# Reordering of the per-step script in the odd layer's combined projection and attention phase

A Trainium2 kernel in raw Bass, reviewed for correctness before it was run.

## The reference

~~~python
import math
import jax, jax.numpy as jnp
from jax import lax
import numpy as np
D_MODEL = 1024
BATCH = 1
SEQ = 256
DEPTH = 2
GRID_W = 64
CTX_LEN = 256
N_EVEN = (DEPTH + 1) // 2
N_ODD = DEPTH // 2
D_FF = 4 * D_MODEL
NORM_EPS = 1e-6
NEG_INF = -1e30
FNET_GROUPS = 8
FNET_GROUP_W = 64
FNET_W = FNET_GROUPS * FNET_GROUP_W
SSD_HEAD_DIM = 64
SSD_HEADS = 24
SSD_GROUPS = 4
SSD_HPG = SSD_HEADS // SSD_GROUPS
SSD_STATE = 128
SSD_INNER = SSD_HEADS * SSD_HEAD_DIM
SSD_CONV_DIM = SSD_INNER + 2 * SSD_GROUPS * SSD_STATE
SSD_CONV_W = 5
SSD_CHUNK = 128
EVEN_IN = FNET_W + SSD_INNER + SSD_CONV_DIM + 2 * SSD_HEADS
EVEN_MIX = FNET_W + SSD_INNER
HEAD_DIM = 64
WIN_Q_HEADS = 8
WIN_KV_HEADS = 2
WIN_GQA = WIN_Q_HEADS // WIN_KV_HEADS
WIN_RADIUS = 128
WIN_BLOCK = 128
NA_HEADS = 8
NA_ROWS = 8
NA_COLS = 16
ODD_IN = (WIN_Q_HEADS + 2 * WIN_KV_HEADS) * HEAD_DIM + 3 * NA_HEADS * HEAD_DIM
ODD_MIX = (WIN_Q_HEADS + NA_HEADS) * HEAD_DIM
ROPE_THETA = 10000.0
kernel_name = "hybrid_fourier_ssd_window_na_prefix_trunk"
def rms_norm(x, g):
    xf = x.astype(jnp.float32)
    y = xf * lax.rsqrt(jnp.mean(xf * xf, axis=-1, keepdims=True) + NORM_EPS)
    return (y * g.astype(jnp.float32)).astype(x.dtype)
def modulate(x, shift, scale):
    return x * (1 + scale) + shift
def sq_relu_mlp(x, w1, w2):
    return jnp.square(jax.nn.relu(x @ w1)) @ w2
def axial_rope_tables(n_tokens):
    pos = jnp.arange(n_tokens)
    row = (pos // GRID_W).astype(jnp.float32)
    col = (pos % GRID_W).astype(jnp.float32)
    n_freq = HEAD_DIM // 4
    inv = ROPE_THETA ** (-jnp.arange(n_freq, dtype=jnp.float32) / n_freq)
    ang = jnp.stack([row[:, None] * inv, col[:, None] * inv], axis=1)
    return jnp.cos(ang), jnp.sin(ang)
def apply_axial_rope(x, cos, sin):
    b, l, h, dh = x.shape
    xr = x.astype(jnp.float32).reshape(b, l, h, 2, 2, dh // 4)
    x1, x2 = xr[..., 0, :], xr[..., 1, :]
    cs, sn = cos[:, None], sin[:, None]
    out = jnp.stack([x1 * cs - x2 * sn, x2 * cs + x1 * sn], axis=-2)
    return out.reshape(b, l, h, dh).astype(x.dtype)
def centred_depthwise_conv(x, w, bias):
    k = w.shape[0]
    y = lax.conv_general_dilated(x, w[:, None, :].astype(x.dtype), window_strides=(1,),
                                 padding=[(k // 2, k // 2)], dimension_numbers=("NWC", "WIO", "NWC"),
                                 feature_group_count=x.shape[-1])
    return y + bias.astype(x.dtype)
def fourier_mix(u):
    b, l, _ = u.shape
    ug = u.astype(jnp.float32).reshape(b, l, FNET_GROUPS, FNET_GROUP_W)
    f = jnp.fft.fft2(ug, axes=(1, 3), norm="ortho")
    return jnp.real(f).reshape(b, l, FNET_W).astype(u.dtype)
def ssd_inputs(u_xbc, u_dt, conv_w, conv_b, dt_bias):
    b, l = u_xbc.shape[:2]
    xbc = jax.nn.silu(centred_depthwise_conv(u_xbc, conv_w, conv_b)).astype(jnp.float32)
    gn = SSD_GROUPS * SSD_STATE
    xs = xbc[..., :SSD_INNER].reshape(b, l, SSD_GROUPS, SSD_HPG, SSD_HEAD_DIM)
    bm = xbc[..., SSD_INNER:SSD_INNER + gn].reshape(b, l, SSD_GROUPS, SSD_STATE)
    cm = xbc[..., SSD_INNER + gn:].reshape(b, l, SSD_GROUPS, SSD_STATE)
    dt = jax.nn.softplus(u_dt.astype(jnp.float32).reshape(b, l, 2, SSD_GROUPS, SSD_HPG) + dt_bias)
    return xs, bm, cm, dt
def ssd_scan(xs, dt, a, bm, cm, h0):
    b, l = xs.shape[:2]
    nc, q = l // SSD_CHUNK, SSD_CHUNK
    xdt = (xs * dt[..., None]).reshape(b, nc, q, SSD_GROUPS, SSD_HPG, SSD_HEAD_DIM)
    a_cum = jnp.cumsum((dt * a).reshape(b, nc, q, SSD_GROUPS, SSD_HPG), axis=2)
    bc = bm.reshape(b, nc, q, SSD_GROUPS, SSD_STATE)
    cc = cm.reshape(b, nc, q, SSD_GROUPS, SSD_STATE)
    lower = jnp.tril(jnp.ones((q, q), dtype=bool))
    seg = a_cum[:, :, :, None] - a_cum[:, :, None, :]
    decay = jnp.exp(jnp.where(lower[:, :, None, None], seg, NEG_INF))
    cb = jnp.einsum("bclgn,bcsgn->bclsg", cc, bc)
    y_diag = jnp.einsum("bclsgr,bcsgrp->bclgrp", cb[..., None] * decay, xdt)
    decay_to_end = jnp.exp(a_cum[:, :, -1:] - a_cum)
    states = jnp.einsum("bcsgn,bcsgrp->bcgrpn", bc, xdt * decay_to_end[..., None])
    chunk_decay = jnp.exp(a_cum[:, :, -1])
    def carry_state(h, inp):
        s_c, d_c = inp
        return h * d_c[..., None, None] + s_c, h
    h_last, h_enter = lax.scan(carry_state, h0, (jnp.moveaxis(states, 1, 0), jnp.moveaxis(chunk_decay, 1, 0)))
    h_enter = jnp.moveaxis(h_enter, 0, 1)
    y_off = jnp.einsum("bclgn,bcgrpn->bclgrp", cc, h_enter) * jnp.exp(a_cum)[..., None]
    return (y_diag + y_off).reshape(b, l, SSD_GROUPS, SSD_HPG, SSD_HEAD_DIM), h_last
def bidir_ssd(xs, bm, cm, dt, a, h0_fwd, h0_bwd):
    y_f, h_f = ssd_scan(xs, dt[:, :, 0], a[0], bm, cm, h0_fwd)
    flip = lambda t: jnp.flip(t, axis=1)
    y_b, h_b = ssd_scan(flip(xs), flip(dt[:, :, 1]), a[1], flip(bm), flip(cm), h0_bwd)
    return y_f + flip(y_b), h_f, h_b
def ssd_output(y, xs, z, d_skip, norm_g):
    b, l = y.shape[:2]
    y = (y + d_skip[..., None] * xs).reshape(b, l, SSD_INNER) * jax.nn.silu(z.astype(jnp.float32))
    yg = y.reshape(b, l, SSD_GROUPS, SSD_INNER // SSD_GROUPS)
    yg = yg * lax.rsqrt(jnp.mean(yg * yg, axis=-1, keepdims=True) + NORM_EPS)
    return (yg.reshape(b, l, SSD_INNER) * norm_g.astype(jnp.float32)).astype(z.dtype)
def even_mixer(uc, ul, w_in, conv_w, conv_b, dt_bias, a_log, d_skip, ssd_norm_g, w_out, need_ctx):
    s1 = FNET_W
    s2 = s1 + SSD_INNER
    s3 = s2 + SSD_CONV_DIM
    fc, zc, xbcc, dtc = jnp.split(uc @ w_in, [s1, s2, s3], axis=-1)
    fl, zl, xbcl, dtl = jnp.split(ul @ w_in, [s1, s2, s3], axis=-1)
    a = -jnp.exp(a_log.astype(jnp.float32)).reshape(2, SSD_GROUPS, SSD_HPG)
    dtb = dt_bias.astype(jnp.float32).reshape(2, SSD_GROUPS, SSD_HPG)
    dsk = d_skip.astype(jnp.float32).reshape(SSD_GROUPS, SSD_HPG)
    xs_c, b_c, c_c, dt_c = ssd_inputs(xbcc, dtc, conv_w, conv_b, dtb)
    xs_l, b_l, c_l, dt_l = ssd_inputs(xbcl, dtl, conv_w, conv_b, dtb)
    h0 = jnp.zeros((uc.shape[0], SSD_GROUPS, SSD_HPG, SSD_HEAD_DIM, SSD_STATE), jnp.float32)
    y_c, h_f, h_b = bidir_ssd(xs_c, b_c, c_c, dt_c, a, h0, h0)
    y_l, _, _ = bidir_ssd(xs_l, b_l, c_l, dt_l, a, h_f, h_b)
    ol = jnp.concatenate([fourier_mix(fl), ssd_output(y_l, xs_l, zl, dsk, ssd_norm_g)], axis=-1) @ w_out
    oc = None
    if need_ctx:
        oc = jnp.concatenate([fourier_mix(fc), ssd_output(y_c, xs_c, zc, dsk, ssd_norm_g)], axis=-1) @ w_out
    return oc, ol
def context_attention(qc, kc, vc, sink):
    b, n = qc.shape[:2]
    s = jnp.einsum("bqhgd,bkhd->bhgqk", qc, kc).astype(jnp.float32) * (HEAD_DIM ** -0.5)
    if sink is not None:
        s_sink = jnp.broadcast_to(sink.astype(jnp.float32)[None, :, :, None, None], s.shape[:-1] + (1,))
        s = jnp.concatenate([s, s_sink], axis=-1)
    p = jax.nn.softmax(s, axis=-1)[..., :kc.shape[1]]
    o = jnp.einsum("bhgqk,bkhd->bqhgd", p.astype(vc.dtype), vc)
    return o.reshape(b, n, -1)
def window_attention(q, k, v, kc, vc, sink):
    b, l = q.shape[:2]
    nb = l // WIN_BLOCK
    n_ctx = kc.shape[1]
    qb = q.reshape(b, nb, WIN_BLOCK, WIN_KV_HEADS, WIN_GQA, HEAD_DIM)
    def band(t):
        tb = jnp.pad(t.reshape(b, nb, WIN_BLOCK, WIN_KV_HEADS, HEAD_DIM), ((0, 0), (1, 1), (0, 0), (0, 0), (0, 0)))
        return jnp.concatenate([tb[:, :-2], tb[:, 1:-1], tb[:, 2:]], axis=2)
    kb, vb = band(k), band(v)
    scale = HEAD_DIM ** -0.5
    s_loc = jnp.einsum("bnqhgd,bnshd->bnhgqs", qb, kb).astype(jnp.float32) * scale
    qpos = jnp.arange(nb)[:, None] * WIN_BLOCK + jnp.arange(WIN_BLOCK)[None]
    kpos = (jnp.arange(nb)[:, None] - 1) * WIN_BLOCK + jnp.arange(3 * WIN_BLOCK)[None]
    valid = ((jnp.abs(qpos[:, :, None] - kpos[:, None, :]) <= WIN_RADIUS)
             & (kpos[:, None, :] >= 0) & (kpos[:, None, :] < l))
    s_loc = jnp.where(valid[None, :, None, None], s_loc, NEG_INF)
    s_ctx = jnp.einsum("bnqhgd,bchd->bnhgqc", qb, kc).astype(jnp.float32) * scale
    s_sink = jnp.broadcast_to(sink.astype(jnp.float32).reshape(WIN_KV_HEADS, WIN_GQA)[None, None, :, :, None, None],
                              s_loc.shape[:-1] + (1,))
    p = jax.nn.softmax(jnp.concatenate([s_loc, s_ctx, s_sink], axis=-1), axis=-1)
    p_loc = p[..., :3 * WIN_BLOCK].astype(v.dtype)
    p_ctx = p[..., 3 * WIN_BLOCK:3 * WIN_BLOCK + n_ctx].astype(v.dtype)
    o = jnp.einsum("bnhgqs,bnshd->bnqhgd", p_loc, vb) + jnp.einsum("bnhgqc,bchd->bnqhgd", p_ctx, vc)
    return o.reshape(b, l, WIN_Q_HEADS * HEAD_DIM)
def neighbourhood_attention(q, k, v, kc, vc, rpb):
    b, l, h, dh = q.shape
    rows = l // GRID_W
    kr = min(NA_ROWS, rows)
    r = jnp.arange(rows)
    row_idx = jnp.clip(r - kr // 2, 0, rows - kr)[:, None] + jnp.arange(kr)[None]
    cols = jnp.arange(GRID_W)
    col_start = jnp.clip(cols - NA_COLS // 2, 0, GRID_W - NA_COLS)
    col_ok = (cols[None] >= col_start[:, None]) & (cols[None] < col_start[:, None] + NA_COLS)
    qg = q.reshape(b, rows, GRID_W, h, dh)
    kg = k.reshape(b, rows, GRID_W, h, dh)[:, row_idx]
    vg = v.reshape(b, rows, GRID_W, h, dh)[:, row_idx]
    scale = HEAD_DIM ** -0.5
    s_loc = jnp.einsum("brwhd,brkuhd->bhrwku", qg, kg).astype(jnp.float32) * scale
    row_off = row_idx - r[:, None] + (NA_ROWS - 1)
    col_off = jnp.clip(cols[None] - cols[:, None] + (NA_COLS - 1), 0, 2 * NA_COLS - 2)
    bias = rpb.astype(jnp.float32)[:, row_off[:, None, :, None], col_off[None, :, None, :]]
    s_loc = jnp.where(col_ok[:, None, :], s_loc + bias[None], NEG_INF)
    s_ctx = jnp.einsum("brwhd,bchd->bhrwc", qg, kc).astype(jnp.float32) * scale
    n_loc = kr * GRID_W
    p = jax.nn.softmax(jnp.concatenate([s_loc.reshape(b, h, rows, GRID_W, n_loc), s_ctx], axis=-1), axis=-1)
    p_loc = p[..., :n_loc].reshape(b, h, rows, GRID_W, kr, GRID_W).astype(v.dtype)
    p_ctx = p[..., n_loc:].astype(v.dtype)
    o = jnp.einsum("bhrwku,brkuhd->brwhd", p_loc, vg) + jnp.einsum("bhrwc,bchd->brwhd", p_ctx, vc)
    return o.reshape(b, l, h * dh)
def odd_mixer(uc, ul, w_in, q_norm_win, k_norm_win, sink_win, q_norm_na, k_norm_na, rpb_na, w_out, cos, sin, need_ctx):
    wq = WIN_Q_HEADS * HEAD_DIM
    wk = WIN_KV_HEADS * HEAD_DIM
    nh = NA_HEADS * HEAD_DIM
    splits = [wq, wq + wk, wq + 2 * wk, wq + 2 * wk + nh, wq + 2 * wk + 2 * nh]
    def heads(p):
        b, l = p.shape[:2]
        qw, kw, vw, qn, kn, vn = jnp.split(p, splits, axis=-1)
        qw = rms_norm(qw.reshape(b, l, WIN_Q_HEADS, HEAD_DIM), q_norm_win)
        kw = rms_norm(kw.reshape(b, l, WIN_KV_HEADS, HEAD_DIM), k_norm_win)
        vw = vw.reshape(b, l, WIN_KV_HEADS, HEAD_DIM)
        qn = rms_norm(qn.reshape(b, l, NA_HEADS, HEAD_DIM), q_norm_na)
        kn = rms_norm(kn.reshape(b, l, NA_HEADS, HEAD_DIM), k_norm_na)
        vn = vn.reshape(b, l, NA_HEADS, HEAD_DIM)
        return qw, kw, vw, qn, kn, vn
    qwc, kwc, vwc, qnc, knc, vnc = heads(uc @ w_in)
    qwl, kwl, vwl, qnl, knl, vnl = heads(ul @ w_in)
    qwl = apply_axial_rope(qwl, cos, sin)
    kwl = apply_axial_rope(kwl, cos, sin)
    ol = jnp.concatenate([window_attention(qwl, kwl, vwl, kwc, vwc, sink_win),
                          neighbourhood_attention(qnl, knl, vnl, knc, vnc, rpb_na)], axis=-1) @ w_out
    oc = None
    if need_ctx:
        b, n = uc.shape[:2]
        oc = jnp.concatenate([
            context_attention(qwc.reshape(b, n, WIN_KV_HEADS, WIN_GQA, HEAD_DIM), kwc, vwc,
                              sink_win.reshape(WIN_KV_HEADS, WIN_GQA)),
            context_attention(qnc.reshape(b, n, NA_HEADS, 1, HEAD_DIM), knc, vnc, None)], axis=-1) @ w_out
    return oc, ol
def setup_inputs(seed: int = 0) -> dict:
    key = jax.random.key(seed)
    ks = jax.random.split(key, 32)
    f32 = jnp.float32
    D = D_MODEL
    def nrm(k, shape, s):
        return jax.random.normal(k, shape, f32) * s
    dt0 = jnp.exp(jax.random.uniform(ks[14], (N_EVEN, 2, SSD_HEADS), f32, math.log(1e-3), math.log(1e-1)))
    return {
        "x": nrm(ks[0], (BATCH, SEQ, D), 1.0),
        "c": nrm(ks[1], (BATCH, D), 1.0),
        "ctx": nrm(ks[2], (BATCH, CTX_LEN, D), 1.0),
        "c_ctx": nrm(ks[3], (D,), 1.0),
        "w_mod": nrm(ks[4], (DEPTH, D, 6 * D), 0.5 * D ** -0.5),
        "b_mod": nrm(ks[5], (DEPTH, 6 * D), 0.01),
        "norm_mix_g": 1.0 + nrm(ks[6], (DEPTH, D), 0.02),
        "norm_ff_g": 1.0 + nrm(ks[7], (DEPTH, D), 0.02),
        "w_ff1": nrm(ks[8], (DEPTH, D, D_FF), D ** -0.5),
        "w_ff2": nrm(ks[9], (DEPTH, D_FF, D), D_FF ** -0.5),
        "w_in_even": nrm(ks[10], (N_EVEN, D, EVEN_IN), D ** -0.5),
        "conv_w": nrm(ks[11], (N_EVEN, SSD_CONV_W, SSD_CONV_DIM), SSD_CONV_W ** -0.5),
        "conv_b": nrm(ks[12], (N_EVEN, SSD_CONV_DIM), 0.01),
        "dt_bias": dt0 + jnp.log(-jnp.expm1(-dt0)),
        "a_log": jnp.log(jax.random.uniform(ks[15], (N_EVEN, 2, SSD_HEADS), f32, 1.0, 16.0)),
        "d_skip": 1.0 + nrm(ks[16], (N_EVEN, SSD_HEADS), 0.02),
        "ssd_norm_g": 1.0 + nrm(ks[17], (N_EVEN, SSD_INNER), 0.02),
        "w_out_even": nrm(ks[18], (N_EVEN, EVEN_MIX, D), EVEN_MIX ** -0.5),
        "w_in_odd": nrm(ks[19], (N_ODD, D, ODD_IN), D ** -0.5),
        "q_norm_win": 1.0 + nrm(ks[20], (N_ODD, HEAD_DIM), 0.02),
        "k_norm_win": 1.0 + nrm(ks[21], (N_ODD, HEAD_DIM), 0.02),
        "sink_win": nrm(ks[22], (N_ODD, WIN_Q_HEADS), 0.5),
        "q_norm_na": 1.0 + nrm(ks[23], (N_ODD, HEAD_DIM), 0.02),
        "k_norm_na": 1.0 + nrm(ks[24], (N_ODD, HEAD_DIM), 0.02),
        "rpb_na": nrm(ks[25], (N_ODD, NA_HEADS, 2 * NA_ROWS - 1, 2 * NA_COLS - 1), 0.02),
        "w_out_odd": nrm(ks[26], (N_ODD, ODD_MIX, D), ODD_MIX ** -0.5),
    }
def reference(x, c, ctx, c_ctx, w_mod, b_mod, norm_mix_g, norm_ff_g, w_ff1, w_ff2,
              w_in_even, conv_w, conv_b, dt_bias, a_log, d_skip, ssd_norm_g, w_out_even,
              w_in_odd, q_norm_win, k_norm_win, sink_win, q_norm_na, k_norm_na, rpb_na, w_out_odd):
    hl, hc = x, ctx
    cos, sin = axial_rope_tables(x.shape[1])
    silu_c = jax.nn.silu(c)
    silu_cc = jax.nn.silu(c_ctx)
    for i in range(DEPTH):
        need_ctx = i < DEPTH - 1
        mod_l = (silu_c @ w_mod[i] + b_mod[i])[:, None, :]
        mod_c = (silu_cc @ w_mod[i] + b_mod[i])[None, None, :]
        sh1_l, sc1_l, g1_l, sh2_l, sc2_l, g2_l = jnp.split(mod_l, 6, axis=-1)
        sh1_c, sc1_c, g1_c, sh2_c, sc2_c, g2_c = jnp.split(mod_c, 6, axis=-1)
        ul = modulate(rms_norm(hl, norm_mix_g[i]), sh1_l, sc1_l)
        uc = modulate(rms_norm(hc, norm_mix_g[i]), sh1_c, sc1_c)
        if i % 2 == 0:
            j = i // 2
            oc, ol = even_mixer(uc, ul, w_in_even[j], conv_w[j], conv_b[j], dt_bias[j], a_log[j],
                                d_skip[j], ssd_norm_g[j], w_out_even[j], need_ctx)
        else:
            j = i // 2
            oc, ol = odd_mixer(uc, ul, w_in_odd[j], q_norm_win[j], k_norm_win[j], sink_win[j],
                               q_norm_na[j], k_norm_na[j], rpb_na[j], w_out_odd[j], cos, sin, need_ctx)
        hl = hl + g1_l * ol
        hl = hl + g2_l * sq_relu_mlp(modulate(rms_norm(hl, norm_ff_g[i]), sh2_l, sc2_l), w_ff1[i], w_ff2[i])
        if need_ctx:
            hc = hc + g1_c * oc
            hc = hc + g2_c * sq_relu_mlp(modulate(rms_norm(hc, norm_ff_g[i]), sh2_c, sc2_c), w_ff1[i], w_ff2[i])
    return hl
_drawn_inputs = setup_inputs
def setup_inputs(seed=0):
    import zlib
    import numpy as np
    out = dict(_drawn_inputs(seed))
    spreads = {}
    factors = {'norm_mix_g': 7.014,
     'norm_ff_g': 4.619,
     'conv_b': 8.0,
     'd_skip': 64.0,
     'ssd_norm_g': 8.0,
     'q_norm_win': 24.086,
     'k_norm_win': 24.601,
     'sink_win': 8.0,
     'q_norm_na': 23.526,
     'k_norm_na': 8.0,
     'rpb_na': 64.0}
    for name, (base, spread) in spreads.items():
        noise = np.random.default_rng([zlib.crc32(name.encode()), seed]).standard_normal(out[name].shape)
        drawn = base * np.exp(spread * noise) if base else spread * noise
        out[name] = __import__('jax').numpy.asarray(drawn.astype(out[name].dtype))
    for name, factor in factors.items():
        out[name] = (out[name] * factor).astype(out[name].dtype)
    return out
~~~

## The kernel before

This version passed the check below.

Parts that the change does not touch are left out, as marked.

~~~python
import math
from contextlib import ExitStack
import concourse.bass as bass
from concourse import mybir
import numpy as np
ALU = mybir.AluOpType
ACT = mybir.ActivationFunctionType
AX = mybir.AxisListType.X
F32 = mybir.dt.float32
F32R = mybir.dt.float32r
P = 128
D = 1024
SEQ = 256
CTX = 256
T = SEQ + CTX
NCH = T // P
KT = D // P
NMOD = 6 * KT
D_FF = 4 * D
EPS = 1e-6
NEG = -1e30
GRID_W = 64
FN_W = 512
FN_T = FN_W // P
G = 4
R = 6
HD = 64
GX = R * HD
XT = GX // P
NS = 128
NH = G * R
INNER = NH * HD
COL_Z = FN_W
COL_X = COL_Z + INNER
COL_B = COL_X + INNER
COL_C = COL_B + G * NS
COL_DT = COL_C + G * NS
CONV_T = (INNER + 2 * G * NS) // P
CONV_W = 5
PADW = SEQ + CONV_W - 1
RING = 4
BASE = 16512
AHEAD = 2
LEAD = 3
FF_CHUNKS = D_FF // D
QUADS = 4
# ... lines 47 to 51 left out
MRH = 2 * MR0
HT = KT // 2
# ... lines 54 to 56 left out
MOD_WITH = (0, 1, 2, 4, 5, 7, 9, 11, 13, 14)
MOD_AFTER = (0, 2, 4, 5, 7, 8, 10, 11)
MOD_ROW, MOD_COL, MOD_ADD = 14, 15, 15
B_GEMM = (0, 1)
B_TR = 2
B_AUX = (3, 7)
B_SEG = 4
B_Y = 6
B_TOK = (4, 5, 6, 7)
X_BANKS = (3, 5, 6, 0, 1)
SCAN_F = (2, 3, 0, 1)
SCAN_B = (3, 2, 1, 0)
STATES = [("f", 2), ("b", 3), ("f", 3), ("b", 2), ("f", 0), ("b", 1)]
NQ = 16
NKH = 10
ODD_AT = {"qn": (768, SEQ), "kn": (1280, T), "qw": (0, SEQ), "kw": (512, T)}
ODD = [(kind, int(i), ODD_AT[kind][0] + P * int(i), ODD_AT[kind][1]) if kind != "v" else ("v", int(i), 640 if i == "0" else 1664 + P * int(i), T)
       for kind, i in (q.split(".") for q in ("v.0 kw.0 kn.0 kn.1 v.1 qw.0 qw.1 kn.2 qw.2 qw.3 kn.3 qn.0 v.2 qn.1 v.3 qn.2 v.4 qn.3").split())]
NORM_FF0, NORM_MIX1, NORM_FF1 = ("norm", 0, "ff"), ("norm", 1, "mix"), ("norm", 1, "ff")
LEADS = [NORM_FF0, NORM_MIX1, NORM_FF1]
LEAD_BANKS = (4, 5)
FIRST_STEP, BESIDE = 11, 8
HOISTED = 3
HI_ON_ACT = (0, 1, 2, 4, 6)
MOD_AFTER_LEAD = (3, 4, 6, 7, 8, 9, 10, 11)
def constants():
# ... lines 83 to 96 left out
    dfts = np.zeros((P, 2, SEQ))
    for k in range(2):
        dfts[:, k, 0:EVEN_W] = np.cos(angl)[k * P:(k + 1) * P, 0:EVEN_W]
        dfts[:, k, EVEN_W:SEQ] = -np.sin(angl)[k * P:(k + 1) * P, 1:SEQ // 2]
    pick = np.zeros((P, PICK_W))
    for q in range(QUADS):
        pick[32 * q, 2 * q] = pick[32 * q + 1, 2 * q + 1] = 1
    for q in range(4):
        pick[q, 2 * QUADS + q % 2] = 1
    c0 = np.concatenate([ident] + tri[:2] + [ones, pick] + tri[2:] + [dftw, dfts.reshape(P, -1)], axis=1).astype(np.float32)
    f = (10000.0 ** (-np.arange(16, dtype=np.float32) / 16)).astype(np.float32)
    pos = np.arange(SEQ)
    row, col = (pos // GRID_W).astype(np.float32), (pos % GRID_W).astype(np.float32)
    cos = np.zeros((P, SEQ)); sin = np.zeros((P, SEQ)); perm = np.zeros((P, P))
    for p in range(P):
        d = p % 64
        axis, half, n = d // 32, (d % 32) // 16, d % 16
        a = ((row, col)[axis] * f[n]).astype(np.float32)
        cos[p] = np.cos(a)
        sin[p] = np.sin(a) * (-1 if half == 0 else 1)
        perm[p + (16 if half == 0 else -16), p] = 1.0
    dup = np.zeros((2, P, P))
    for p in range(P):
        dup[0, p % 64, p] = 1.0
        dup[1, 64 + p % 64, p] = 1.0
    heads = (j // 64 == i // 64)
    qq, kk = np.arange(P)[:, None], np.arange(P)[None, :]
    win = np.stack([np.where(kk <= qq, 0, NEG), np.where(kk >= qq, 0, NEG)], 1)
    c1 = np.concatenate([cos, sin, perm, dup[0], dup[1], heads,
                         win.reshape(P, -1)], axis=1).astype(np.float32)
    return c0, c1
ATTN = [(t, qt) for t in range(8) for qt in range(2)]
NORM0 = ("norm", 0, "mix")
PICK_W = 64
C0_A = 4 * P + PICK_W
C0_W = 6 * P + 2 * P + 2 * SEQ + PICK_W
EVEN_W = SEQ // 2 + 1
C1_W = 2 * SEQ + 4 * P + 2 * P
def script():
    s = [("vecs",)]
    pending, due = [], []
    def unit_done():
        for d in due:
            d[0] -= 1
        while due and due[0][0] <= 0:
            s.append(due.pop(0)[1])
    def mods(g, k):
        s.append(("mu", g, k))
        unit_done()
        if k == KT - 1:
            due.extend([[1, ("mrow", g)], [2, ("mcol", g)]])
    s.append(("xsq",))
    s += [("xin", f) for f in range(HT)]
    s += [("mu", 0, k) for k in (0, 1)] + [("xnt", f) for f in (0, 1)]
    s += [("mu", 0, k) for k in (2, 3, 4)] + [("xnt", f) for f in (2, 3)]
    s += [("mu", 0, k) for k in (5, 6, 7)] + [("wload", u) for u in range(2)]
    s += [("mrow", 0), ("xnt", 4), ("xnt", 5), ("mcol", 0), ("wsplit", 0), NORM0, ("xnt", 6), ("xnt", 7), ("xin", HT)]
    s += [("mu", 1, 0), ("mu", 1, 1), ("early", 0), ("mu", 1, 2), ("mu", 1, 3), ("early", 1), ("mu", 1, 4), ("mu", 1, 5),
          ("mu", 1, 6), ("mu", 1, 7), ("wload", 2), ("prime",), ("mrow", 1), ("early", 2), ("mcol", 1), ("early", 3), ("half",)]
    s += [("xin", f) for f in range(HT + 1, KT)]
    def gemm(kind, i):
        for t in pending:
            s.append(("silu" if ("taps", t) in s else "taps", t))
        s.append(("gemm", kind, i))
        pending[:] = [t for t in pending if ("silu", t) not in s]
        unit_done()
        if kind == "conv":
            pending.append(i)
    rest = [(j, k) for j in range(2, NR0) for k in range(KT)]
    dft = {2: [("dtraw",)], 3: [("dtcol",)], 4: [("dtcum",)], 5: [("arow",)], 6: [("dftw", 0)], 7: [("dfts", 0), ("dftw", 1)], 8: [("dfts", 1), ("dftw", 2)]}
    for n, (kind, t) in enumerate([("conv", t) for t in conv_tiles(0)] + [("fn", t) for t in range(FN_T)]):
        gemm(kind, t)
        for g, k in rest[MOD_WITH[n]:MOD_WITH[n + 1]]:
            mods(g, k)
        s.extend(dft.get(n, []))
    for g, k in rest[MOD_WITH[9]:]:
        mods(g, k)
    s += [("silu", t) for t in pending if ("taps", t) in s]
    pending[:] = [t for t in pending if ("silu", t) not in s]
    s += [("dfts", 2), ("dftw", 3), ("dfts", 3)]
    for g in range(G):
        zs = [("z", XT * g + i) for i in range(XT)]
        if g < G - 1:
            convs = [("conv", t) for t in conv_tiles(g + 1)]
            slots = convs + [None] * (5 - len(convs)) + zs
        else:
            slots = zs + [None] + [("outA", m) for m in range(4)]
        def slot(n):
            if slots[n]:
                gemm(*slots[n])
        def states(i, n):
            for d, ch in STATES[i:i + n]:
                s.append(("state", g, d, ch))
        def mixsplits(half, *tiles):
            if g == G - 1:
                s.extend(("mixsplit", half, f) for f in tiles)
        ch = SCAN_F
        if g == 0:
            s += [("toks", g, c_) for c_ in ch]
            s.append(("cb", g))
            s.append(("seg", g, "f", ch[0]))
        slot(0)
        states(0, 3)
        if g:
            s.append(("ysum", g - 1))
        states(3, 3)
        s.append(("seg", g, "b", ch[0]))
        mixsplits(0, 0)
        last = g == G - 1
        if last:
            s.extend(("xskip", g, i) for i in range(XT))
            s.append(("seg", g, "f", ch[1]))
        slot(1)
        if not last:
            s.extend(("xskip", g, i) for i in range(XT))
        if g:
            s.append(("ynorm", g - 1))
        mixsplits(0, 1)
        for n in range(NCH):
            if n < NCH - 1 and not last:
                s.append(("seg", g, "f", ch[n + 1]))
            if n:
                s.append(("yt", g, ch[n - 1]))
            s.append(("yoff", g, ch[n]))
            mixsplits(0, *((), (2, 3), (6, 7), ())[n])
            if last and n == 0:
                s.append(("seg", g, "b", ch[1]))
            slot(2 + n)
            if last and 0 < n < NCH - 1:
                s.append(("seg", g, "f", ch[n + 1]))
            mixsplits(0, *((), (4,), (), ())[n])
            if n < NCH - 1 and not (last and n == 0):
                s.append(("seg", g, "b", ch[n + 1]))
            mixsplits(0, *((), (5,), (), ())[n])
            s.append(("y", g, ch[n]))
        s.append(("yt", g, ch[-1]))
        slot(6)
        if g < G - 1:
            s += [("toks", g + 1, c_) for c_ in ch[:2]]
            s.append(("cb", g + 1))
            slot(7)
            s += [("toks", g + 1, c_) for c_ in ch[2:]]
            s.append(("seg", g + 1, "f", ch[0]))
        s.append(("ygate", g))
    gemm("outA", 3)
    s.append(("ysum", G - 1))
    gemm("outA", 4)
    mixsplits(1, 0, 1)
    gemm("outA", 5)
    s.append(("ynorm", G - 1))
    mixsplits(1, 2, 3)
    gemm("outA", 6)
    mixsplits(1, 4, 5)
    gemm("outA", 7)
    mixsplits(1, 6, 7)
    s.append(("vprep", NORM_FF0))
    for m in range(KT):
        gemm("outB", m)
        if m:
            s.append(("vrow", NORM_FF0, m - 1))
    s += [NORM_FF0, ("lead", NORM_FF0), ("mlp", 0), NORM_MIX1, ("lead", NORM_MIX1)]
    def attend(j):
        if j == BESIDE:
            s.append(("S", j + 1))
        if j < BESIDE:
            order = [("S", j + 1), ("PT", j), ("max", j + 1), ("O", j - 1), ("exp", j + 1)]
            if j >= 2 and j % 2 == 0:
                order += [("ohi", j // 2 - 1), ("olo", j // 2 - 1)]
        else:
            order = [("S", j + 2), ("ohi", (j - 2) // 2), ("max", j + 1), ("scale", j), ("olo", (j - 2) // 2), ("exp", j + 1), ("PT", j), ("O", j - 1)]
        for kind, i in order:
            if kind in ("ohi", "olo"):
                if j < BESIDE or j % 2 == 1:
                    s.append((kind, i))
            elif 0 <= i < len(ATTN):
                s.append((kind, i))
    for n in range(FIRST_STEP + len(ATTN) + 1):
        j = n - FIRST_STEP
        if 0 < j < BESIDE:
            s.append(("scale", j))
        if n < len(ODD):
            gemm(*ODD[n][:2])
        behind = lambda back: [o[:2] for i, o in enumerate(ODD) if max(i, 1) == n - back]
        norms = [("hnorm",) + o for o in behind(2) if o[0] != "v"]
        turns = [("rot",) + o for o in behind(3) if o[0] in ("kw", "qw")]
        if j >= 0:
            s.extend(turns)
        s.extend(("hstat",) + o for o in behind(1) if o[0] != "v")
        if j < BESIDE - 1:
            s.extend(norms)
        if j < 0:
            s.extend(turns)
        if j == 0:
            s.append(("scale", j))
        s.extend(("vtok", o[1]) for o in behind(1) if o[0] == "v")
        for q in range(2):
            s.extend(("dup", q) for o in behind(6 + q) if o[0] == "kw")
        if j >= -1:
            attend(j)
        if j >= BESIDE - 1:
            s.extend(norms)
    s += [("ohi", len(ATTN) // 2 - 1), ("olo", len(ATTN) // 2 - 1)]
    s += [("grow",), ("vprep", NORM_FF1)]
    for m in range(KT):
        gemm("outO", m)
        if m:
            s.append(("vrow", NORM_FF1, m - 1))
    s += [NORM_FF1, ("lead", NORM_FF1), ("htok",), ("mlp", 1), ("out",)]
    return s
def mlp_plan(layer, after=MOD_AFTER):
    g = [("ff1", m) for m in range(KT)] + [("ff2", m) for m in range(KT)]
    plan = []
    for n, q in enumerate(g):
        plan.append(q)
        if layer == 0 and n in after:
            plan.append(("mod", after.index(n)))
    return plan
def conv_tiles(g):
    return [12 + g, 16 + g] + [XT * g + i for i in range(XT)]
def trunk(nc, x, ctx, w_mod, vectors, w_ff1, w_ff2, w_in_even, w_dt, w_out_even, w_in_odd, rpb_na, w_out_odd,
          consts0, consts1, out):
    steps = script()
    def tile_of(w, t):
        return w[bass.ds(t, 1)].rearrange("t p k n -> (t p) k n")
    def mod_rows(layer, k, col, width):
        return w_mod[layer][P * k:P * k + P, bass.ds(col, width)]
    def source(kind, i):
        if kind == "fn":
            return tile_of(w_in_even, i)
        if kind == "z":
            return tile_of(w_in_even, COL_Z // P + i)
        if kind == "conv":
            return tile_of(w_in_even, COL_X // P + i)
        if kind in ("outA", "outB"):
            return tile_of(w_out_even, KT * (kind == "outB") + i)
        if kind == "outO":
            return tile_of(w_out_odd, i)
        return tile_of(w_in_odd, {o[:2]: o[2] for o in ODD}[(kind, i)] // P)
    unit, jobs, filled_by, freed_by, free_before = {}, {}, {}, {}, {}
    n_x = n_gemm = n_aux = n_sq = n_var = n_h = n_mix = 0
    seen = {}
    in_full = {b: 0 for b in range(8)}
    in_free = {b: 0 for b in range(8)}
    last = {}
    consumed = []
    def job(key, bank, freed=None, filled=None, n=1):
        if not filled:
            in_full[bank] += n
        if not freed:
            in_free[bank] += n
        jobs[key] = (bank, in_full[bank] - n + 1)
        filled_by[key] = filled or (f"full{bank}", jobs[key][1])
        freed_by[key] = freed or (f"free{bank}", in_free[bank])
        free_before[key] = last.get(bank)
        last[bank] = freed_by[key]
    for st in steps:
        k = st[0]
        nk = seen[k] = seen.get(k, 0) + 1
        if k == "mu":
            if st[2] == 0:
                job(("mrow", st[1]), (B_AUX[1], B_SEG, B_SEG, B_AUX[1])[st[1]], filled=("mu_used", KT * (st[1] + 1)), freed=("row_done", st[1] + 1))
        elif k == "mcol":
            job(st, B_TR, filled=("mcol_done", st[1] + 1), freed=("modc_done", st[1] + 1))
        elif k == "gemm":
            unit[st] = len(consumed)
            kind = {"fn": "uf_done", "conv": "tap_done", "z": "gate_done", "v": "vT_done"}.get(st[1])
            if kind:
                nk = seen[kind] = seen.get(kind, 0) + 1
            elif st[1][:3] == "out":
                kind, nk = "h_done", n_h + 1
                n_h += 1
            else:
                kind, nk = "sq_done", n_sq + 1
                n_sq += 1
            lead = [o[:2] for o in ODD[:2]].index(st[1:]) if st[1:] in [o[:2] for o in ODD[:2]] else None
            if lead is None:
                job(st, B_GEMM[n_gemm % 2], freed=(kind, nk))
                n_gemm += 1
            else:
                job(st, LEAD_BANKS[lead], freed=("zr_done", 2 * LEADS.index(NORM_MIX1) + lead + 1))
            consumed.append(filled_by[st])
        elif st == ("mlp", 1):
            unit[st] = len(consumed)
            assert n_gemm % 2 == 0
            for i, b in enumerate(B_GEMM):
                job(st + (b,), b, freed=("hr_done", 2 * FF_CHUNKS * KT - 1 + i), n=FF_CHUNKS * KT // 2)
            for q in range(4):
                job(("acc", q), B_TOK[q], freed=("fin_done", q + 1))
        elif k == "grow":
            for q in range(2):
                job((k, q), B_TOK[q], freed=("grow_done", q + 1))
        elif k == "htok":
            for q in range(4):
                job((k, q), B_TOK[q], freed=("htok_done", q + 1))
        elif k == "mlp":
            unit[st] = len(consumed)
            assert n_gemm % 2 == 0
            n_h += FF_CHUNKS * KT
            for i, b in enumerate(B_GEMM):
                job(st + (b,), b, freed=("h_done", n_h - 1 + i), n=FF_CHUNKS * KT)
            if st[1] == 0:
                job(st + ("mrow",), B_AUX[1], filled=("mfull_done", MG1), freed=("row_done", NR0 + MG1))
                job(st + ("mcol",), B_TR, filled=("mcol_done", NR0 + MG1), freed=("modc_done", NR0 + MG1))
            consumed += [None] * (FF_CHUNKS * 2 * KT - 4) + [(f"full{b}", in_full[b] - i) for i in (1, 0) for b in B_GEMM]
        elif k == "xin":
            n_h += 1
            job(st, X_BANKS[n_x % 5] if n_x < 8 else X_BANKS[n_x % 3], freed=("h_done", n_h))
            n_x += 1
        elif k == "xnt":
            job(st, X_BANKS[n_x % 5] if n_x < 8 else X_BANKS[n_x % 3], freed=("xnt_done", st[1] + 1))
            n_x += 1
        elif st == NORM0:
            pass
        elif k == "lead":
            j = LEADS.index(st[1])
            job(st, B_Y, filled=("shift_done", j + 1), freed=("cvec_done", j + 1))
            if st[1] != NORM_MIX1:
                for i, b in enumerate(B_GEMM):
                    job(st + (i,), LEAD_BANKS[i], filled=(f"full{b}", in_full[b] + 1), freed=("zr_done", 2 * j + i + 1))
        elif k == "norm":
            n_sq += 1
            n_var += 1
            job(st, B_AUX[0], freed=("var_done", n_var))
        elif k == "dtraw":
            job(st, B_AUX[0], freed=("dtrow_done", 1))
        elif k == "dtcol":
            job(st, B_AUX[0], freed=("dtv_done", 1))
        elif k == "arow":
            job(st, B_AUX[0], freed=("arow_done", 1))
        elif k == "dtcum":
            job(st, B_AUX[0], freed=("dtx_done", 2))
            job(st + ("tot",), B_AUX[0], freed=("dtx_done", 3))
        elif k == "dftw":
            for q in range(2):
                job(st + (q,), (B_AUX[0], B_Y)[q], freed=("vf_done", 2 * st[1] + q + 1))
        elif k == "dfts":
            n_mix += 1
            job(st, B_TR, freed=("mix_done", n_mix))
        elif k == "toks":
            job(st, (B_TR, B_Y)[nk % 2], freed=("xdt_done", nk))
        elif k == "ynorm":
            n_mix += XT
        elif k == "vtok":
            job(st, B_TR, freed=("vtok_done", nk))
        elif k == "ysum":
            n_var += 1
            job(st, B_TR, freed=("var_done", n_var))
        elif k == "state":
            job(st, (B_AUX + (B_Y,))[(nk - 1) % 3], freed=("ent_done", nk))
        elif k == "cb":
            job(st, B_AUX[0])
        elif k == "hstat":
            job(st, B_AUX[n_aux % 2 if st[1:] != ("kn", 3) and st[1] != "qn" else 1], freed=("hv_done", nk))
            n_aux += 1
        elif k == "yoff":
            for i, (q, none) in enumerate((("f", SCAN_F[0]), ("b", SCAN_B[0]))):
                if st[2] != none:
                    job(st + (q,), B_SEG + i)
        elif k == "y":
            job(st, (B_Y, B_TR)[(nk - 1) % 2])
        elif k == "rot":
            job(st, B_Y)
        elif k == "dup":
            job(st, B_TR, freed=("kd_done", st[1] + 1))
        elif k == "S":
            for par in range(2):
                job(st + (par,), (B_SEG, B_GEMM[0])[st[1] % 2 if st[1] > BESIDE else 0] + par)
        elif k == "PT":
            for par in range(2):
                job(st + (par,), (B_TR, B_AUX[0])[par], freed=("pT_done", 2 * st[1] + par + 1))
        elif k == "O" and st[1] % 2 == 0:
            t = st[1] // 2
            job(("Opair", t), B_AUX[1] if t >= 4 and t % 2 == 0 else B_Y, freed=("split_done", 5 * KT + t + 1), filled=("pv_done", 4 * t + 4))
    steps_of = lambda kind: [q for q in steps if q[0] == kind]
    gemms = steps_of("gemm")
    n_even = sum(g[1] in ("conv", "fn", "z", "outA", "outB") for g in gemms)
    loads = {("mlp", 0): gemms[n_even:n_even + LEAD]}
    for u in range(LEAD):
        loads[("wload", u)] = gemms[u:u + 1]
    for i, g in enumerate(gemms):
        loads[g] = gemms[i + LEAD:i + LEAD + 1] if (i < n_even) == (i + LEAD < n_even) else []
    with ExitStack() as stack:
        at = [BASE]
        assert BASE % 256 == 128
        def place(name, shape, dt=F32, offset=None):
            size = 4 * int(np.prod(shape[1:]))
# ... lines 483 to 571 left out
        kdup = place("kdup", [P, 2, T])
        vtok = place("vtok", [P, NCH, 5 * P])
        vtok_end = at[0]
        at[0] = max(at[0], region + 2 * 16384)
# ... lines 576 to 613 left out
        mix_lo = [mixE[:, 1, k, :] if k < 2 else a_lo[:, k, :] for k in range(KT)], [b_lo[:, k, :] for k in range(KT)]
        g_q = {"qw": 28, "kw": 29, "qn": 30, "kn": 31}
        rows = nc.dram_tensor("acum_rows", (2 * G, NCH, R, P), F32, kind="Internal").ap()
        ps = stack.enter_context(nc.psum_tensor("ps", [P, 8, 512], F32))
        sem = lambda n: stack.enter_context(nc.semaphore(n))
# ... lines 619 to 632 left out
        S = {n: sem(n) for n in names}
# ... lines 634 to 672 left out
        def tokens(st):
            return odd_tokens.get(st[1:], SEQ if st[1] == "outO" else T)
        norms = steps_of("norm")
        norm_n = {st: i for i, st in enumerate(norms)}
        h_before = {("norm", 0, "mix"): KT, ("norm", 0, "ff"): 3 * KT,
                    ("norm", 1, "mix"): (3 + FF_CHUNKS) * KT, ("norm", 1, "ff"): (4 + FF_CHUNKS) * KT}
# ... lines 679 to 683 left out
        yo_n = count("yoff")
        qk_n = {q[1:]: i for q, i in count("gemm", ("qn", "kn", "qw", "kw")).items()}
        hn_n, rot_n = count("hnorm"), count("rot")
        hi_on_act = {q: i for i, q in enumerate([q for q in steps if q[0] == "mixsplit" and (q[1] == 1 or q[2] < 2)])}
        cb_n, hstats = count("cb"), steps_of("hstat")
        dirs = {"f": 0, "b": 1}
        scans = {"f": SCAN_F, "b": SCAN_B}
# ... lines 691 to 753 left out
        def _(sp):
# ... lines 755 to 773 left out
            for st in steps:
# ... lines 775 to 839 left out
                elif st[0] == "mlp":
                    L = st[1]
# ... lines 842 to 905 left out
        def _(act):
# ... lines 907 to 914 left out
            def plain_high(st, f):
# ... lines 916 to 931 left out
                for i in range(ntok // SEQ):
                    nc.scalar.activation(u32[:, f % 2, SEQ * i:SEQ * i + SEQ], hT[:, f, SEQ * i:SEQ * i + SEQ], ACT.Copy,
                                         scale=coefA[:, f, i:i + 1]).then_inc(signal(act_seq), 1)
                act.wait_ge(*latest())
                nc.scalar.activation(a_hi[:, f, c_:c_ + ntok], u32[:, f % 2, 0:ntok], ACT.Copy).then_inc(signal(vhi_done), 1)
            act.dma_start(vec[:, :, :], vectors).then_inc(vec_in, 16)
            act.dma_start(c0[:, 0:C0_A], consts0[:, 0:C0_A]).then_inc(c0_in, 16)
            for st in steps:
                k = st[0]
                if k == "vecs":
                    act.wait_ge(vec_in, 16)
                    nc.scalar.activation(sct[:, :, :], vt[:, 2, 12:28].rearrange("p (s t) -> p t s", s=2), ACT.Tanh,
                                             scale=0.5).then_inc(signal(th0_done), 1)
                    nc.scalar.activation(nega[:, :], bc[:, 0:48], ACT.Exp).then_inc(signal(th0_done), 1)
                elif k == "xsq":
# ... lines 947 to 950 left out
                    act.wait_ge(consts_set, 2)
                    nc.scalar.activation(xstat[:, 1, :], xstat[:, 0, :], ACT.Sqrt, scale=1.0 / D, bias=eps[:, 0:1]).then_inc(signal(xrms_done), 1)
                elif st == NORM0 or k == "half":
                    h = int(k == "half")
                    act.wait_ge(coef_half, h + 1)
                    for f in range(HT * h, HT * h + HT):
# ... lines 957 to 959 left out
                        for i in range(2):
                            nc.scalar.activation(u32[:, f % 2, SEQ * i:SEQ * i + SEQ], xnT[:, f, SEQ * i:SEQ * i + SEQ], ACT.Identity,
                                                 bias=mod[:, 0, f, i:i + 1], scale=coefA[:, f, i:i + 1]).then_inc(signal(xu_done if i else act_seq), 1)
                        if f == 1:
                            high(1)
# ... lines 965 to 968 left out
                elif k == "norm":
# ... lines 970 to 977 left out
                    act.wait_ge(*filled(st))
                    nc.scalar.activation(sq[:, 1, 0:ntok], ps[:, b, 0:ntok], ACT.Ln, scale=1.0 / D, bias=eps[:, 0:1]).then_inc(signal(var_done), 1)
                    act.wait_ge(*latest())
                    nc.scalar.activation(sq[:, 1, 0:ntok], sq[:, 1, 0:ntok], ACT.Exp, scale=-0.5).then_inc(signal(rstd_done), 1)
                    if st == NORM_FF1:
                        act.wait_ge(*filled(("lead", st)))
# ... lines 984 to 986 left out
                    for f in range(KT):
# ... lines 988 to 992 left out
                        for i in range(ntok // SEQ):
                            last_half = i == ntok // SEQ - 1
                            nc.scalar.activation(u32[:, f % 2, SEQ * i:SEQ * i + SEQ], nt[:, f % 2, SEQ * i:SEQ * i + SEQ], ACT.Identity,
                                                 bias=mod[:, st[1], shift_of[st] + f, i:i + 1], scale=coefA[:, f, i:i + 1]).then_inc(signal(uo_done if last_half else act_seq), 1)
                        if f in HI_ON_ACT:
                            act.wait_ge(*latest())
# ... lines 999 to 1009 left out
                elif k == "dtcol":
                    act.wait_ge(dtv_done, 1)
                    nc.scalar.activation(dts["t2"][:, :, :], dts["tmp"][:, :, :], ACT.Abs).then_inc(signal(act_seq), 1)
                    act.wait_ge(*latest())
                    nc.scalar.activation(dts["t3"][:, :, :], dts["t2"][:, :, :], ACT.Exp, scale=-1.0).then_inc(signal(dte_done), 1)
                    act.wait_ge(*latest())
                    nc.scalar.activation(dts["ea"][:, :, :], dts["t3"][:, :, :], ACT.Ln, bias=1.0).then_inc(signal(dtln_done), 1)
# ... lines 1017 to 1061 left out
                elif k == "gemm":
# ... lines 1063 to 1065 left out
                    if st[1] == "conv":
# ... lines 1067 to 1073 left out
                        if n >= 2:
                            act.wait_ge(xbc_done, n - 1)
                        nc.scalar.activation(cacc[:, n % 2, :], ps[:, b, :], ACT.Identity, scale=convwT[:, CONV_W // 2, st[2]:st[2] + 1],
                                             bias=convbT[:, st[2]:st[2] + 1]).then_inc(signal(tap_done), 1)
                    elif st[1] == "z":
# ... lines 1079 to 1082 left out
                        else:
                            act.wait_ge(mcol_done, NR0)
                        nc.scalar.activation(zt[:, :], ps[:, b, :], ACT.Tanh, scale=0.5).then_inc(signal(zt_done), 1)
                    elif st[1] in ("qn", "kn", "qw", "kw"):
                        ntok = tokens(st)
                        act.wait_ge(*filled(st))
# ... lines 1089 to 1093 left out
                    elif st[1] == "v":
                        act.wait_ge(*filled(st))
                        if st[2] >= 1:
                            act.wait_ge(*filled(("vtok", st[2] - 1)))
                        nc.scalar.activation(vT[:, :], ps[:, b, :], ACT.Copy).then_inc(signal(vT_done), 1)
                elif k == "toks":
# ... lines 1100 to 1109 left out
                elif k == "xskip":
# ... lines 1111 to 1114 left out
                    nc.scalar.activation(mixF[:, FN_T + XT * g + i, :], xbc[:, g % 2, 2 + i, :], ACT.Copy,
                                         scale=dsk[:, XT * g + i:XT * g + i + 1]).then_inc(signal(xskip_done), 1)
                elif k == "vtok":
                    b = jobs[st][0]
                    act.wait_ge(*filled(st))
                    nc.scalar.activation(vtok[:, :, P * st[1]:P * st[1] + P], ps[:, b, :].rearrange("p (c d) -> p c d", c=NCH), ACT.Copy).then_inc(signal(vtok_done), 1)
                elif k == "seg":
                    n, di = seg_n[st], dirs[st[2]]
# ... lines 1123 to 1126 left out
                    for r in range(R):
                        nc.scalar.activation(ey[:, di, r, :], ey[:, di, r, :], ACT.Relu, scale=-1.0,
                                             bias=acum[:, st[3], head_col(st) + r:head_col(st) + r + 1]).then_inc(signal(act_seq), 1)
                    act.wait_ge(*latest())
                    nc.scalar.activation(ey[:, di, :, :], ey[:, di, :, :], ACT.Exp, scale=-1.0).then_inc(signal(seg_done), 1)
                elif k == "ygate":
                    g = st[1]
                    act.wait_ge(gated, g + 1)
                    nc.scalar.activation(gate[:, :, :], mixF[:, FN_T + XT * g:FN_T + XT * g + XT, :], ACT.Square).then_inc(signal(ysq_done), 1)
                elif k == "ysum":
                    b = jobs[st][0]
                    act.wait_ge(*filled(st))
                    nc.scalar.activation(gate[:, XT - 1, :], ps[:, b, :], ACT.Ln, scale=0.25 / GX, bias=eps[:, 0:1]).then_inc(signal(var_done), 1)
                    act.wait_ge(*latest())
                    nc.scalar.activation(gate[:, XT - 1, :], gate[:, XT - 1, :], ACT.Exp, scale=-0.5).then_inc(signal(rstd_done), 1)
                elif k == "hstat":
                    if qk_n[st[1:]] == 0:
                        act.preload_act_table_set("natural_log_exp_and_others")
# ... lines 1145 to 1147 left out
                    act.wait_ge(*filled(st))
                    nc.scalar.activation(rms_of(st), ps[:, b, 0:odd_tokens[st[1:]]], ACT.Ln, scale=1.0 / HD,
                                         bias=eps[:, 0:1]).then_inc(signal(act_seq), 1)
                    act.wait_ge(*latest())
                    nc.scalar.activation(rms_of(st), rms_of(st), ACT.Exp, scale=-0.5).then_inc(signal(hs_done), 1)
                elif k == "mixsplit" and st in hi_on_act:
                    _, half, f = st
# ... lines 1155 to 1194 left out
                elif k == "mlp":
                    L = st[1]
# ... lines 1197 to 1257 left out
        def _(dve):
# ... lines 1259 to 1298 left out
            for st in steps:
# ... lines 1300 to 1601 left out
                elif k == "mlp":
                    L = st[1]
# ... lines 1604 to 1658 left out
                elif k == "hnorm":
                    dve.wait_ge(hs_done, qk_n[st[1:]] + 1)
                    dve.wait_ge(qraw_done, qk_n[st[1:]] + 1)
                    x_ = ktile(*st[1:])
                    key = ("hstat",) + st[1:]
                    r_, b = rms_of(key), jobs[key][0]
                    c_ = u32[:, 0, 0:odd_tokens[st[1:]]]
# ... lines 1666 to 1676 left out
                elif k == "rot":
# ... lines 1678 to 1684 left out
                    v.tensor_tensor(x_, rp[:, 0, :], rp[:, 1, :], ALU.add).then_inc(signal(rope_done), 1)
                elif k == "dup":
                    b = jobs[st][0]
                    dve.wait_ge(*filled(st))
                    v.tensor_copy(kdup[:, st[1], :], ps[:, b, :]).then_inc(signal(kd_done), 1)
                elif k == "max":
# ... lines 1691 to 1714 left out
                    else:
                        v.tensor_scalar(sm[:, 0, i % 3, :], sm[:, 3, i % 3, :], -1.0, None, ALU.mult).then_inc(signal(max_done), 1)
                elif k == "scale":
                    i = st[1]
                    t, qt = ATTN[i]
# ... lines 1720 to 1747 left out
        def _(pe):
# ... lines 1749 to 1780 left out
            for st in steps:
# ... lines 1782 to 2087 left out
                elif k == "mlp":
                    L = st[1]
# ... lines 2090 to 2139 left out
                    with pe.Fori(1, FF_CHUNKS, 1) as cc:
                        one_pass(cc, False)
                elif k == "hstat":
                    ntok = odd_tokens[st[1:]]
                    n_sq += 1
# ... lines 2145 to 2150 left out
                    mm(ps[:, b, 0:ntok], cuts["heads"], sq[:, qk_n[st[1:]] % 2, 0:ntok], start=True, stop=True).then_inc(filling(st), 1)
                elif k == "vtok":
                    pe.wait_ge(vT_done, st[1] + 1)
                    b = jobs[st][0]
# ... lines 2155 to 2159 left out
                elif k == "rot":
# ... lines 2161 to 2164 left out
                    mm(ps[:, b, 0:SEQ], cuts["perm"], ktile(*st[1:])[:, 0:SEQ], start=True, stop=True).then_inc(filling(st), 1)
                elif k == "dup":
                    pe.wait_ge(rope_done, rot_n[("rot", "kw", 0)] + 1)
                    b = jobs[st][0]
                    if free_before[st]:
                        pe.wait_ge(*emptied(st))
                    mm(ps[:, b, :], cuts[f"dup{st[1]}"], kT[:, 0, :], start=True, stop=True).then_inc(filling(st), 1)
                elif k == "S":
                    i = st[1]
# ... lines 2174 to 2197 left out
                elif k == "O":
# ... lines 2199 to 2208 left out
                    for kk in range(NCH):
                        for par in range(2):
                            col = HD * (t // 2) if t < 4 else P + HD * (2 * (t - 4) + par)
                            ins = mm(ps[HD * par:HD * par + HD, b, P * qt:P * qt + P], vtok[:, kk, col:col + HD], pT[:, i % 2, par, P * kk:P * kk + P],
                                     start=(kk == 0), stop=(kk == NCH - 1), skip_group_check=True)
                            if kk == NCH - 1:
                                ins.then_inc(pv_done, 1)
_INS = ["x", "ctx", "w_mod", "vectors", "w_ff1", "w_ff2", "w_in_even", "w_dt", "w_out_even", "w_in_odd", "rpb_na", "w_out_odd"]
def vectors(inputs):
# ... lines 2218 to 2223 left out
    cols += [np.tile(get(name), (1, 2)) for name in ("q_norm_win", "k_norm_win", "q_norm_na", "k_norm_na")]
# ... lines 2225 to 2252 left out
def kernel(**inputs):
# ... lines 2254 to 2261 left out
    for name, a in arrays.items():
        maps[f"in_{name}"] = a
        args.append(nc.dram_tensor(f"in_{name}", a.shape, _mybir.dt.from_np(a.dtype), kind="ExternalInput").ap())
    args.append(nc.dram_tensor("out_0", (1, SEQ, D), _mybir.dt.float32, kind="ExternalOutput").ap())
# ... lines 2266 to 2269 left out
~~~

## The change

The odd layer interleaves the q/k/v projections with the attention pipeline, one step of each per trip. The change regroups the housekeeping of a trip (statistics, normalisation, rotation, value transposes). Before attention starts it runs in its old order. Once attention is under way, `attend(j)` goes first, so that scores, transposes and exponentials start earlier and the housekeeping fills the gaps behind them.

~~~diff
--- before.py
+++ after.py
@@ -278,24 +278,21 @@
             gemm(*ODD[n][:2])
         behind = lambda back: [o[:2] for i, o in enumerate(ODD) if max(i, 1) == n - back]
         norms = [("hnorm",) + o for o in behind(2) if o[0] != "v"]
         turns = [("rot",) + o for o in behind(3) if o[0] in ("kw", "qw")]
-        if j >= 0:
-            s.extend(turns)
-        s.extend(("hstat",) + o for o in behind(1) if o[0] != "v")
-        if j < BESIDE - 1:
-            s.extend(norms)
+        stats = [("hstat",) + o for o in behind(1) if o[0] != "v"]
+        values = [("vtok", o[1]) for o in behind(1) if o[0] == "v"]
         if j < 0:
-            s.extend(turns)
-        if j == 0:
-            s.append(("scale", j))
-        s.extend(("vtok", o[1]) for o in behind(1) if o[0] == "v")
-        for q in range(2):
-            s.extend(("dup", q) for o in behind(6 + q) if o[0] == "kw")
-        if j >= -1:
+            s.extend(stats + norms + turns + values)
+            for q in range(2):
+                s.extend(("dup", q) for o in behind(6 + q) if o[0] == "kw")
+            if j == -1:
+                attend(j)
+        else:
             attend(j)
-        if j >= BESIDE - 1:
-            s.extend(norms)
+            s.extend(turns + stats + norms + values)
+            if j == 0:
+                s.append(("scale", j))
     s += [("ohi", len(ATTN) // 2 - 1), ("olo", len(ATTN) // 2 - 1)]
     s += [("grow",), ("vprep", NORM_FF1)]
     for m in range(KT):
         gemm("outO", m)
~~~

## The check

The check is the build for the chip, then a run in the instruction-level simulator with its race detector on. The run must end, and the outputs must be finite and agree with the reference within bounds. The ways it can end:

A. it passes
B. a data race: two accesses to the same memory (SBUF, PSUM or DRAM) that nothing orders, a PSUM bank conflict among them
C. a semaphore race: a wait that different increments can meet, or an increment or clear that is not ordered with a wait and can change what the wait sees
D. deadlock or hang: instructions wait on each other for ever, whether the build finds the cycle, the simulator stops, or the run times out
E. NaN or inf turns up in an output or on the way
F. wrong values: finite, but they differ from the reference by more than the check allows
G. a read of memory that was never written or still holds another tile's data, or an access out of bounds
H. the build refuses the kernel: no space, an operand or instruction that the hardware rules do not allow, or a check of the builder such as low-precision accumulation
I. the chip stops the program with an error

## The review, before the run

The script is a single list, and each engine walks it in order with `for st in steps:`. Moving an entry therefore changes the program order of every engine that handles it. The bank bookkeeping (`free_before`, `filled_by`) is recomputed from the new order, so the counts follow the list. The open question is whether the new order can be executed.

**Steps with j < 0 (n = 0..10).** The old order was `hstat`, `hnorm`, `rot`, `vtok`, `dup`, `attend(-1)`. The new order is the same. `dup` is now emitted only here; `kw.0` has index 1, so its two dups fall at n = 7 and 8 (j = -4 and -3). None is lost.

**Step j = 0 (n = 11).** `behind(3)` gives index 8, `qw.2`. `behind(2)` gives index 9, `qw.3`. `behind(1)` gives index 10, `kn.3`. The new list is:
- `gemm qn.0`
- `S 1`, `PT 0`, `max 1`, `exp 1`
- `rot qw.2`, `hstat kn.3`, `hnorm qw.3`
- `scale 0`

`scale 0` used to come before `attend(0)`; now it comes after. At every other step `scale j` still precedes `PT j`.

The scaling has to precede the transpose. `O` produces head dimension on partitions and queries along the free axis, so the per-query softmax factor must already be in `pT`. PT's own lines are not shown, but a PE wait on the DVE's scale is needed there.

- PE runs `S 1`, then stops at `PT 0` for `scale 0`. Its `rot qw.2` matmul, `mm(ps[:, b, 0:SEQ], cuts["perm"], ...)`, comes later in its program.
- DVE runs `max 1`, which `S 1` satisfies, then reaches `rot qw.2`. That step ends in `v.tensor_tensor(x_, rp[:, 0, :], rp[:, 1, :], ALU.add)` and needs the permuted product from PSUM. `scale 0` comes later in its program.

PE waits for DVE and DVE waits for PE. Per the Trainium skill's "PSUM — Partial Sum Buffer" page, VectorE's queue is strict FIFO and matmuls keep program order, so neither engine can step past its wait.

**Step j = 1 (n = 12), independently.** `attend(1)` contains `O 0`, which opens `("Opair", 0)` on `B_Y` (bank 6). That job is filled at `pv_done` 4 and freed by `split_done` 5·KT+1 = 41. All four `pv_done` increments need both `O 0` and `O 1`, two each. `O 1` and `ohi 0`/`olo 0` belong to `attend(2)`, at n = 13.

`rot qw.3` (index 9, n = 12) now follows `O 0`, and its job is also on `B_Y`. Its `free_before` is therefore `split_done` 41. PE would wait before `rot qw.3` for an event that needs PE's own later `O 1`. The old order put `turns` first for j >= 0, so this rotation had bank 6 before the pair opened. Moving `scale 0` alone would not cure the step.

**Checked and found safe.**
- Operand readiness of S: `rot qw.2` (j = 0) feeds `S 4` at j = 3; `rot qw.3` (j = 1) feeds `S 6` at j = 5; `hnorm qn.0` (j = 2) feeds `S 8` at j = 7; `hnorm qn.3` (j = 8) feeds `S 14` at j = 12.
- Values: `vtok 4` is emitted at n = 17, long before the last head pairs read it.
- `vtok` and `PT` share bank 2. `vtok` now waits on `pT_done` of the step's own PT, which needs nothing from `vtok`.
- `hstat` of `kn.3` and all `qn` stays on bank 7. It meets the odd-layer pairs there only at t = 4 and 6, after the last `hstat`.
- `S 1` on banks 4 and 5 still follows `S 0`.
- Shapes, dtypes, tiles and numerics are unchanged. Everything before n = 11 is identical to the passing version, so no earlier race or uninitialised read is expected.

The place that deserves the least trust is the `else:` branch: `attend(j)` ahead of `turns`, with `scale` for j = 0 at the very end.

Chances: A 3%, B 1%, C 1%, D 92%, E 0%, F 1%, G 1%, H 1%, I 0%.

Forecast: D.

## The result

The version deadlocked.

~~~text
DeadlockException: Deadlock detected!
simulate(): machine quiescent with 13 timeline(s) still parked — deadlock:
  core 0 I-2424: parked on SemWait { wait: SyncWait { sync_type: semaphore, id: 102, ant_name: Some("bank_full2"), wait_mode: sem_ge_imm, wait_value: Some(29), wait_reg: None }, receive_overhead_ns: 8 }
  core 0 I-2426: parked on DeviceAcquire { device: Engine { engine: Activation, component: WAIT_STAGE }, role: OTHER, parts: DeviceParts { mask: 65535, mode: 0 } }
  core 0 I-2428: parked on DeviceAcquire { device: Engine { engine: Activation, component: WAIT_STAGE }, role: OTHER, parts: DeviceParts { mask: 65535, mode: 0 } }
  core 0 I-2429: parked on DeviceAcquire { device: Engine { engine: Activation, component: WAIT_STAGE }, role: OTHER, parts: DeviceParts { mask: 65535, mode: 0 } }
  core 0 I-2430: parked on DeviceAcquire { device: Engine { engine: Activation, component: WAIT_STAGE }, role: OTHER, parts: DeviceParts { mask: 65535, mode: 0 } }
  core 0 I-2432: parked on DeviceAcquire { device: Engine { engine: Activation, component: WAIT_STAGE }, role: OTHER, parts: DeviceParts { mask: 65535, mode: 0 } }
  core 0 I-4954: parked on SemWait { wait: SyncWait { sync_type: semaphore, id: 106, ant_name: Some("bank_full6"), wait_mode: sem_ge_imm, wait_value: Some(37), wait_reg: None }, receive_overhead_ns: 11 }
  core 0 I-618: parked on SemWait { wait: SyncWait { sync_type: semaphore, id: 100, ant_name: Some("bank_full0"), wait_mode: sem_ge_imm, wait_value: Some(65), wait_reg: None }, receive_overhead_ns: 0 }
  core 0 I-9428: parked on SemWait { wait: SyncWait { sync_type: semaphore, id: 224, ant_name: Some("prob_done"), wait_mode: sem_ge_imm, wait_value: Some(1), wait_reg: None }, receive_overhead_ns: 12 }
  core 0 I-976: parked on SemWait { wait: SyncWait { sync_type: semaphore, id: 176, ant_name: Some("h_done"), wait_mode: sem_ge_imm, wait_value: Some(57), wait_reg: None }, receive_overhead_ns: 35 }
  core 0 I-978: parked on DeviceAcquire { device: Engine { engine: Pool, component: WAIT_STAGE }, role: OTHER, parts: DeviceParts { mask: 65535, mode: 0 } }
  Core 0: PE waits for DVE, DVE waits for PE.
  The program has branches, so an instruction said to be still to come may never run.
  Core 0: PE is stuck at I-9428 (EventSemaphore, just before kernel.py:2193): prob_done (Sem224) is 0 and must be >= 1. DVE I-4976 (TensorScalarPtr, kernel.py:1729) would add 1, but comes 13 instructions after I-4954, where DVE is stuck; 31 more instructions would add to it.
[cut]
~~~

## The repair

A later version passed the same check. Against the failing version:

~~~diff
--- before.py
+++ after.py
@@ -266,38 +266,37 @@
             order = [("S", j + 2), ("ohi", (j - 2) // 2), ("max", j + 1), ("scale", j), ("olo", (j - 2) // 2), ("exp", j + 1), ("PT", j), ("O", j - 1)]
         for kind, i in order:
             if kind in ("ohi", "olo"):
                 if j < BESIDE or j % 2 == 1:
                     s.append((kind, i))
             elif 0 <= i < len(ATTN):
                 s.append((kind, i))
     for n in range(FIRST_STEP + len(ATTN) + 1):
         j = n - FIRST_STEP
-        if 0 < j < BESIDE:
+        if 0 <= j < BESIDE:
             s.append(("scale", j))
         if n < len(ODD):
             gemm(*ODD[n][:2])
         behind = lambda back: [o[:2] for i, o in enumerate(ODD) if max(i, 1) == n - back]
         norms = [("hnorm",) + o for o in behind(2) if o[0] != "v"]
         turns = [("rot",) + o for o in behind(3) if o[0] in ("kw", "qw")]
         stats = [("hstat",) + o for o in behind(1) if o[0] != "v"]
         values = [("vtok", o[1]) for o in behind(1) if o[0] == "v"]
         if j < 0:
             s.extend(stats + norms + turns + values)
             for q in range(2):
                 s.extend(("dup", q) for o in behind(6 + q) if o[0] == "kw")
             if j == -1:
                 attend(j)
         else:
+            s.extend(turns)
             attend(j)
-            s.extend(turns + stats + norms + values)
-            if j == 0:
-                s.append(("scale", j))
+            s.extend(stats + norms + values)
     s += [("ohi", len(ATTN) // 2 - 1), ("olo", len(ATTN) // 2 - 1)]
     s += [("grow",), ("vprep", NORM_FF1)]
     for m in range(KT):
         gemm("outO", m)
         if m:
             s.append(("vrow", NORM_FF1, m - 1))
     s += [NORM_FF1, ("lead", NORM_FF1), ("htok",), ("mlp", 1), ("out",)]
     return s
 def mlp_plan(layer, after=MOD_AFTER):
~~~

## Which parts matter

Each of these was run through the same check:

- only the part of the repair at lines 275 to 275 (from `if 0 < j < BESIDE:`) of the failing version: failed with a data race ("RaceCondition: Single-core race (core 0) / READ(prob_130) without proper synchronization with prior op WRITE(prob_130) which is DVE instruction #885, but this READ is only synchronized with DVE instructions through #881. / Prior Instruction I-4992 : DVE TensorScalarPtr wait:S[rs_done]>=3 out=[dt.float32@prob_130_set+1024:[[3072, 128], [1, 512]]] in=[dt.float32@prob_130_set+1024:[[3072, 128], [1, 512]], dt.float32@sm_128_set+26:[[36, 128], [1, 1]]] op0=AluOpType.mult reverse0=False op1=AluOpType.bypass reverse1=False apply_transpose=False is_tensor_scalar")
- only the part of the repair at lines 291 to 294 (from `attend(j)`) of the failing version: deadlocked, as before

## Why

**The cause.** For j >= 0 the change puts `attend(j)` first and `s.extend(turns + stats + norms + values)` after it. `s.append(("scale", j))` for j == 0 comes last. The printed loops of SP, ScalarE, DVE and PE each walk this one list with `for st in steps:`.

At j = 0, n = 11. There `behind(3)` is index 8, `qw.2`, and `behind(2)` is index 9, `qw.3`. The list reads: gemm `qn.0`, `S 1`, `PT 0`, `max 1`, `exp 1`, `rot qw.2`, `hstat kn.3`, `hnorm qw.3`, `scale 0`.

**The loop.**
- PE reaches `PT 0` before the matmul of `rot qw.2`. It is stuck with `prob_done` at 0, needing 1.
- DVE reaches `rot qw.2` before `scale 0`. It is stuck at I-4954 on `bank_full6` >= 37. The instruction that would raise `prob_done`, I-4976, comes 13 instructions later.

So PE waits for DVE's `scale 0`, which lies behind DVE's rotation. DVE waits for PE's rotation matmul, which lies behind PE's `PT 0`.

**The numbers agree.** Counted default fills of bank 6 before the rotations:
- `xin`/`xnt`: 5
- `dftw`: 4
- `toks`: 8
- `state`: 8
- `y`: 8

That makes 33. The rotations of `kw.0`, `qw.0`, `qw.1` and `qw.2` bring it to 34, 35, 36 and 37, so 37 is `rot qw.2`.

Bank 2 has 28 fills before `PT 0`: 4 `dfts`, 8 `toks`, 4 `ysum`, 8 `y`, 2 `vtok` and 2 `dup`. ScalarE's wait for 29 is therefore a wait for the first half of `PT 0`. It follows from the loop and does not start it.

**The repair.** `if 0 <= j < BESIDE:` emits `scale 0` at the head of its trip, before `PT 0`, and the late copy is deleted. `s.extend(turns)` before `attend(j)` puts the rotation matmul ahead of PE's wait. Producers now precede consumers in the list, so this is a cure and does not merely silence the check. `stats + norms + values` stay behind `attend(j)` in the passing version, so that part of the change is not the fault.

**The partial runs.**
- With line 275 alone, `scale 0` is emitted twice. The run raced on `prob`. The likely reason is that the second copy raises `prob_done` two more times, so the wait of `PT 1` is met before `scale 1` has written. The lines of `PT` and `scale` that would confirm this are left out.
- With lines 291 to 294 alone, no `scale 0` exists, since line 275 still says `0 < j`. The run deadlocked. `PT 0` must then wait for `scale 1`. That needs `exp 1`, which ScalarE can reach only after `PT 0`. This chain is read from the order; no report is printed for it.

The two edits of `scale` thus belong together.

**Not settled.** Neither partial run tests moving `scale 0` once, with `turns` left behind `attend(j)`. By the job table that should still hang at j = 1. There `O 0` opens `("Opair", 0)` on bank 6, and `rot qw.3` comes after it on the same bank. That bank is freed only by `split_done` 41, after `pv_done` 4, which needs `O 1` of the next trip. This is not run, and PE's wait lines in `rot` are left out. Nor was `turns` first with the late `scale 0` kept run. That order also breaks the reported loop, so the evidence does not show that both moves are needed.

## On a chip

It would very likely hang on a chip too. VectorE's queue is strict FIFO and PE pulls only weight loads ahead, so neither engine could step past its wait; the Trainium skill's page "Debugging Trainium Hangs" lists unsatisfiable semaphore waits as a cause of hangs. No chip run is shown.

## The review in hindsight

The forecast D was right, and for the cause the tool names. The deciding step was to write out the j = 0 list and read it once per engine: "PE runs `S 1`, then stops at `PT 0` for `scale 0`", against DVE reaching `rot qw.2` before `scale 0`. The review deduced the PE wait from where the softmax factor has to be applied, since PT's lines are left out; the report confirms it as `prob_done`. The fill count of bank 6, available from the printed job table, would also have predicted the 37.

Its second loop, on bank 6 at j = 1, rests on the printed `Opair` job. It remains untested: "Moving `scale 0` alone would not cure the step" is matched by neither partial run, because the one with line 275 emits `scale 0` twice and stops at a race first.

## What to carry to other kernels

When one script sets the program order of several in-order engines, write out the changed trip and read it once per engine. For every wait, check that its producer is not queued behind a step that itself waits for the waiter. Look hardest at the first trip, where a prologue case such as `scale 0` is placed by its own condition. When such a step moves, add the new emission and delete the old one together: here the run with one copy too many raced, and the run with none deadlocked.
